# A change to a kernel

A Trainium2 kernel in raw Bass. Each change is traced through the code before it is run; then its result is given, and at the end why.

## The inputs

From the reference program:

~~~python
D_MODEL = 1024
BATCH = 1
SEQ = 256
DEPTH = 1
N_HEADS_A = 8
HEAD_DIM = 64
N_KV_GROUPS = 2
Q_PER_GROUP = N_HEADS_A // N_KV_GROUPS
D_ATTN = N_HEADS_A * HEAD_DIM
D_KV = N_KV_GROUPS * HEAD_DIM
CMP_BLOCK = 32
CMP_STRIDE = 16
CMP_HIDDEN = 256
SLC_BLOCK = 64
N_SELECT = 16
N_LOCAL = 2
WINDOW = 512
Q_CHUNK = 128
ATTN_SCALE = HEAD_DIM ** -0.5
NEG = -1e30
FORCE_SCORE = 1e4
D_RNN = D_MODEL
N_RNN_BLOCKS = 16
RNN_BLOCK = D_RNN // N_RNN_BLOCKS
CONV_WIDTH = 4
LRU_C = 8.0
D_FF = 4 * D_MODEL
EPS = 1e-6
IN_SIZES = (D_ATTN, D_KV, D_KV, D_KV, D_KV, D_KV, D_KV, N_HEADS_A * 3, D_RNN, D_RNN, D_MODEL, D_MODEL)
IN_SPLITS = tuple(int(v) for v in np.cumsum(IN_SIZES)[:-1])
D_IN = int(sum(IN_SIZES))
NA_HEADS = 8
NB_HEADS = 8
NB_KV_HEADS = 2
GRID_W = 64
NA_KH_MAX = 8
NA_KW = 16
WIN = 128
BLOCK = 128
ROPE_THETA = 10000.0
D_FF_2 = 2816
WIDTH_A = NA_HEADS * HEAD_DIM
WIDTH_BQ = NB_HEADS * HEAD_DIM
WIDTH_BKV = NB_KV_HEADS * HEAD_DIM
_drawn_inputs = setup_inputs
def setup_inputs(seed=0):
    out = dict(first_inputs(seed))
    for name, value in second_inputs(seed + 1).items():
        if name != "x":
            out[name + "_2"] = value
    return out
def setup_inputs(seed=0):
    import zlib
    import numpy as np
    out = dict(_drawn_inputs(seed))
    spreads = {}
    factors = {'norm1_w': 6.506,
     'cmp_pos_k': 8.0,
     'cmp_pos_v': 3.28,
     'conv_b': 3.733,
     'lru_b_a': 8.0,
     'lru_b_i': 8.0,
     'norm2_w': 2.992,
     'ffn1_norm_2': 6.591,
     'mix_norm_2': 8.0,
     'na_rpb_2': 6.469,
     'sink_logit_2': 8.0,
     'ffn2_norm_2': 7.382,
     'final_norm_2': 2.737}
    for name, (base, spread) in spreads.items():
        noise = np.random.default_rng([zlib.crc32(name.encode()), seed]).standard_normal(out[name].shape)
        drawn = base * np.exp(spread * noise) if base else spread * noise
        out[name] = __import__('jax').numpy.asarray(drawn.astype(out[name].dtype))
    for name, factor in factors.items():
        out[name] = (out[name] * factor).astype(out[name].dtype)
    return out
~~~

## The kernel

This version passes the check below. Parts that the changes do not touch are left out, as marked.

~~~python
from contextlib import ExitStack
import numpy as np
import concourse.bass as bass
from concourse import mybir
F32 = mybir.dt.float32
F32R = mybir.dt.float32r
ALU = mybir.AluOpType
ACT = mybir.ActivationFunctionType
AX_X = mybir.AxisListType.X
P = 128
T = 256
TT = T // P
D = 1024
KT = D // P
DH = 64
NH = 8
GR = 2
NC = 15
CH = 256
NPOS = 16
CW = 4
PW = 2048
R = 3
QSCALE = -(DH ** -0.5)
EPS = 1e-6
ROOT = D ** -0.5
BIG = 1e30
# ... lines 28 to 34 stand in the diff
ML_STEPS = 16
F1 = ML + 2 * ML_STEPS
# ... lines 37 to 45 left out
C_ID, C_MHALF, C_TRIU, C_ZERO, C_CAUS, C_PERM, C_CMP, C_VALID, C_NA, C_COS, C_SIN = (
# ... lines 47 to 52 left out
def constants():
# ... lines 54 to 59 left out
    for tt in range(TT):
# ... lines 61 to 72 left out
    half = DH // 2
# ... lines 74 to 78 left out
def build(nc, a, out):
    ctx = ExitStack()
    with ctx:
        def sb(name, shape, dt=F32):
            return ctx.enter_context(nc.sbuf_tensor(name, shape, dt))
        def sem(name):
            return ctx.enter_context(nc.semaphore(name))
        raw = sb("raw", [P, R, PW])
        wh = sb("wh", [P, R, PW], F32R)
        wl = sb("wl", [P, R, PW], F32R)
        actp = sb("actp", [P, 2, KT, T], F32R)
        acth, actl = actp[:, 0], actp[:, 1]
# ... lines 91 to 93 left out
        mrgl = sb("mrgl", [P, KT, T], F32R)
# ... lines 95 to 123 left out
        def carve(at, *shape):
            n = int(np.prod(shape))
            v = arena[:, at:at + n]
            names = "abcd"[:len(shape)]
            if len(shape) == 1:
                return v
            return v.rearrange("p (%s) -> p %s" % (" ".join(names), " ".join(names)),
                               **{k: s for k, s in zip(names, shape)})
        xrp = carve(0, KT, T + CW - 1)
        xc = carve(2080, KT, T)
        igx = carve(4128, KT, T)
        gru = carve(6176, KT, T)
        qT = carve(8224, 4, T)
# ... lines 137 to 143 stand in the diff
        atok = carve(14368, TT, NH * DH)
        flat = carve(4128, 2, NPOS * 2 * NC)
# ... lines 146 to 150 left out
        pcT = carve(8224, 4, P)
# ... lines 152 to 187 left out
        pair01 = ctx.enter_context(nc.psum_tensor("pair01", [P, 2, 512], F32))
        acc4 = ctx.enter_context(nc.psum_tensor("acc4", [P, 4, 512], F32))
        pair67 = ctx.enter_context(nc.psum_tensor("pair67", [P, 2, 512], F32))
        ps = [pair01[:, i, :] for i in range(2)] + [acc4[:, i, :] for i in range(4)] + [pair67[:, i, :] for i in range(2)]
        ident = cst[:, C_ID:C_ID + P]
# ... lines 193 to 207 left out
        nab_loaded = sem("nab_loaded")
        nab_ready = sem("nab_ready")
# ... lines 210 to 215 stand in the diff
        hi_ready = sem("hi_ready")
        lo_ready = sem("lo_ready")
        panel_done = sem("panel_done")
# ... lines 219 to 252 left out
        ks_evac = sem("ks_evac")
        kw_evac = sem("kw_evac")
        qst_hi = sem("qst_hi")
        qst_ready = sem("qst_ready")
        keys_ready = sem("keys_ready")
# ... lines 258 to 265 left out
        gates_ready = sem("gates_ready")
        hidt_ready = sem("hidt_ready")
# ... lines 268 to 274 stand in the diff
        sc_done = sem("sc_done")
        sc_read = sem("sc_read")
# ... lines 277 to 293 left out
        xr_evac = sem("xr_evac")
# ... lines 295 to 338 left out
        def pv(n, kt, dst):
            return dst[:, n % R, :].rearrange("p (k c) -> p k c", k=kt)
# ... lines 341 to 347 left out
        w_in, w_in2 = a["w_in"][0], a["w_in_2"][0]
        def up_src(w, col, width=256):
            return w[:, bass.ds(col, width)].rearrange("(k p) c -> p k c", p=P)
        def wide_src(w, u, col):
# ... lines 352 to 358 stand in the diff
        col2 = {}
        for u in range(2):
# ... lines 361 to 366 left out
        def _(sp):
            for tt in range(TT):
                sp.dma_start(xt[:, tt, :], a["x"][0, tt * P:(tt + 1) * P, :]).then_inc(x_loaded[tt], 16)
            sp.dma_start(cst[:, 0:C_FIRST], a["consts"][:, 0:C_FIRST]).then_inc(id_loaded, 16)
            sp.dma_start(vec[:, :], a["vectors"]).then_inc(vec_loaded, 16)
            def load(n, kt, src):
                if n >= R:
                    sp.wait_ge(lo_ready, n - R + 1)
                sp.dma_start(pv(n, kt, raw), src).then_inc(panel_loaded[n % R], 16)
            def load_in_loop(i, n, kt, src):
                sp.wait_ge(lo_ready, i * 6 + (n - R + 1))
                sp.dma_start(pv(n, kt, raw), src).then_inc(panel_loaded[n % R], 16)
# ... lines 379 to 388 left out
            for hf, loaded in enumerate((half_loaded, panel_loaded[0])):
                ks = slice(KT // 2 * hf, KT // 2 * (hf + 1))
                sp.dma_start(pv(0, KT, raw)[:, ks, :], up_src(w_in, col1[0])[:, ks, :]).then_inc(loaded, 16)
            for n in range(1, UPA):
                if n in CMPS:
                    name, u = ("cmp_k_w1", "cmp_v_w1")[CMPS.index(n) // 2], CMPS.index(n) % 2
                    load(n, KT, a[name][0, 1024 * u:1024 * (u + 1), :].rearrange("(k p) c -> p k c", p=P))
                elif n >= GB:
# ... lines 397 to 405 stand in the diff
            for u in range(4):
                load(UPR + u, 4, wide_src(a["w_up_rnn"][0], u, 0))
# ... lines 408 to 410 left out
            load(ML, KT, up_src(w1, 0))
            with sp.Fori(0, (ML_STEPS - 1) // 3) as i:
                for m in range(3):
                    n = ML + 1 + 2 * m
                    load_in_loop(i, n, KT, up_src(w1, i * 768 + 256 * (m + 1)))
# ... lines 416 to 430 left out
            for b in (0, 1, 3):
                tt, cs = half_row(b)
                sp.wait_ge(out_ready[b], 1)
                sp.dma_start(out[0, tt * P:(tt + 1) * P, cs], xs[:, tt, cs]).then_inc(stored, 16)
            sp.wait_ge(stored, 16 * 2 * TT)
        @block.gpsimd
        def _(pool):
# ... lines 438 to 446 left out
            def norm_root(r, weighted=False):
                for tt in range(TT):
                    t1, first, second = slice(tt, tt + 1), slice(2 * tt, 2 * tt + 1), slice(2 * tt + 1, 2 * tt + 2)
                    pool.wait_ge(ssq_ready, 4 * (r - 1) + order(r).index(2 * tt) + 1)
                    link(nc.gpsimd.tensor_scalar(part[:, t1], ssq[:, first], EPS, None, ALU.add))
                    pool.wait_ge(ssq_ready, 4 * (r - 1) + order(r).index(2 * tt + 1) + 1)
                    link(nc.gpsimd.tensor_tensor(var[:, t1], ssq[:, second], part[:, t1], ALU.add))
                    nc.gpsimd.tensor_tensor(rstd[:, t1], var[:, t1], mhalf[:, :], ALU.pow).then_inc(rstd_ready, 1)
                    if weighted:
                        pool.wait_ge(wsq_ready, order(r).index(2 * tt + 1) + 1)
# ... lines 457 to 472 left out
            for tt in range(TT):
                t1 = slice(tt, tt + 1)
                pool.wait_ge(left_squared, tt + 1)
                pool.wait_ge(right_squared, tt + 1)
# ... lines 477 to 483 stand in the diff
            pool.wait_ge(bd_zeroed, 1)
            for s, name in enumerate(("lru_w_a", "lru_w_i")):
                pairs = a[name][0].rearrange("(t e) i j -> e i t j", e=2)
                for e in range(2):
                    pool.dma_start(bd[DH * e:DH * (e + 1), :, s, DH * e:DH * (e + 1)], pairs[e]).then_inc(bd_loaded, 16)
# ... lines 489 to 495 left out
            pool.wait_ge(panel_done, ML)
# ... lines 497 to 502 left out
            for tt in range(TT):
                for i in range(4):
                    at = 4 * tt + i
                    for rr in range(2):
                        pool.wait_ge(panel_done, F1 + 3 + 2 * at + rr)
# ... lines 508 to 522 left out
            pool.wait_ge(panel_done, F2)
# ... lines 524 to 537 left out
        def own(odd):
            return slice(DH * odd, DH * odd + DH)
# ... lines 540 to 542 left out
        def head2(k):
            h = k % NH
            if k < NH:
                kh, kl = keys2(h // 4)
                return (qst[:, h, :], kh[:, h % 4, :], kl[:, h % 4, :],
                        [va[:, kt, DH * h:DH * (h + 1)] for kt in range(TT)])
            g = h // 4
            return (qst[:, h, :], mrgl[:, g, :], mrgl[:, GR + g, :],
                    [vbs[:, kt, g, :, :].rearrange("p s d -> p (s d)") for kt in range(TT)])
        def prob_of(k):
            return prob3 if k >= NH and k % 2 else prob2
        def spread_to(j):
            return ps[TURNED[0]][:, 0:T] if j == 3 else ps[3][:, 0:T]
        OUT_A = 5
        LOW, HIGH, LAST = (0, 1), (4, 5), (6, 7)
        GATE_BANKS = (HIGH, LOW)
        UPA_BANKS = (LAST, HIGH)
        UPR_BANKS = (LOW, LAST)
        GATE2_BANKS = (LAST, LOW)
        BR_BANKS = (LAST, LOW)
        MRG_BANKS = ((HIGH, LOW), ((2, 3), LAST))
        def places(slots):
            return {(QKV2 + at // 2, at % 2): k for k, at in enumerate(slots)}
# ... lines 566 to 571 left out
        def _(pe):
            def split(n):
                pe.wait_ge(lo_ready, n + 1)
            def three(out_, lh, ll, rh, rl, start, stop, **kw):
                nc.tensor.matmul(out_, lh, rh, start=start, stop=False, **kw)
                nc.tensor.matmul(out_, lh, rl, start=False, stop=False, **kw)
                return nc.tensor.matmul(out_, ll, rh, start=False, stop=stop, **kw)
            def feature_tile(n, kt, c, out_, ah, al):
                h, l = pv(n, kt, wh), pv(n, kt, wl)
                for k in range(kt):
                    last = three(out_, h[:, k, c * P:(c + 1) * P], l[:, k, c * P:(c + 1) * P],
                                 ah[:, k, :], al[:, k, :], k == 0, k == kt - 1)
                return last
# ... lines 585 to 616 left out
            def turn_part(j, b, ks):
                tt = b // 2
                src = xt if j else xs
                if j:
                    pe.wait_ge(x_summed, 4 * (j - 1) + BY_HALF.index(b) + 1)
# ... lines 622 to 631 left out
            def first_panel(n, outs, j):
# ... lines 633 to 658 left out
                last.then_inc(panel_done, 1)
# ... lines 660 to 707 left out
            def second_panel():
                h, l = pv(1, KT, wh), pv(1, KT, wl)
                pe.wait_ge(hi_ready, 2)
                for c in range(2):
                    cs, out_ = slice(c * P, (c + 1) * P), ps[1][:, c * T:(c + 1) * T]
# ... lines 713 to 724 left out
            def head_score(k):
                if k:
                    pe.wait_ge(masked, k)
                else:
                    pe.wait_ge(q_evac, 2)
                    pe.wait_ge(ks_evac, 1)
                    pe.wait_ge(kw_evac, 1)
                    pe.wait_ge(qst_ready, 2)
                    pe.wait_ge(keys_ready, 2)
# ... lines 734 to 752 left out
            def head_mix(k):
# ... lines 754 to 759 left out
                for e in range(2):
                    nc.tensor.matmul(ps[6][:, e * DH:(e + 1) * DH], probT[:, e * P:(e + 1) * P], vsw[:, 0, e, vs],
                                     start=True, stop=True)
                    for kt in range(TT):
                        c = (2 + 2 * e + kt) * P
                        m = nc.tensor.matmul(ps[6][:, (2 + e) * DH:(3 + e) * DH], probT[:, c:c + P], vsw[:, kt, e, vs],
                                             start=kt == 0, stop=kt == 1)
                m.then_inc(mixed, 1)
            def heads_between(n):
                if 0 <= n - HEADS - 3 < NH:
                    head_mix(n - HEADS - 3)
# ... lines 771 to 792 stand in the diff
                    pe.wait_ge(probT_ready, NH)
                elif n == GA + 2:
                    pe.wait_ge(gr_evac, 4)
                elif n == GB:
                    pe.wait_ge(ga_evac, 2)
                elif n == GB + 2:
                    pe.wait_ge(ga_evac, 4)
            opening_panel().then_inc(panel_done, 1)
            second_panel().then_inc(panel_done, 1)
            for n in range(KCVC, UPA):
                split(n)
                free_bank(n)
                if n in CMPS:
                    s, u = CMPS.index(n) // 2, CMPS.index(n) % 2
                    if n == CMPS[0]:
                        pe.wait_ge(flatl_ready, 1)
                    h, l = pv(n, KT, wh), pv(n, KT, wl)
                    for k in range(KT):
                        at = (u * KT + k) * 4 * NC
                        both = flat2[s][:, at:at + 4 * NC]
                        out_ = ps[7][0:4 * NC, s * CH:(s + 1) * CH]
                        nc.tensor.matmul(out_, both, h[:, k, :], start=u == 0 and k == 0, stop=False)
# ... lines 815 to 820 stand in the diff
                else:
                    for c in range(2):
                        m = feature_tile(n, KT, c, bank1(n)[:, c * T:(c + 1) * T], acth, actl)
# ... lines 824 to 830 stand in the diff
                        m = nc.tensor.matmul(ps[5][0:48, 0:T], gw2[:, k, :], actl[:, k, :], start=False, stop=k == KT - 1)
                    m.then_inc(gates_done, 1)
# ... lines 833 to 843 stand in the diff
                        m = nc.tensor.matmul(ps[5][:, tt * 24:(tt + 1) * 24], gatT[:, tt * P:(tt + 1) * P],
                                             cst[0:48, C_TWOG:C_TWOG + 24], start=True, stop=True)
# ... lines 846 to 908 left out
            for u in range(2):
# ... lines 910 to 912 left out
                token_panel(UPA + u, UPA_BANKS[u], midh, midl, 0, True, True).then_inc(panel_done, 1)
            pe.wait_ge(rnnl_ready, 2)
            for u in range(4):
# ... lines 916 to 920 left out
                token_panel(UPR + u, UPR_BANKS[u // 2], acth, actl, 4 * (u % 2), u % 2 == 0, u % 2 == 1).then_inc(panel_done, 1)
# ... lines 922 to 924 left out
            def project(n0, e, sg):
                for u in range(4):
                    split(n0 + u)
                    pe.wait_ge(mrgl_ready, 4 * e + max(u + 1, 2))
                    down(n0 + u, 2 * u, mrgh, mrgl, u == 0, u == 3,
                         (1, 4)[e] if u == 3 else None).then_inc(panel_done, 1)
# ... lines 931 to 935 left out
            def ffn_up(n, pair, summed=None, between=None):
# ... lines 937 to 940 left out
                m.then_inc(panel_done, 1)
            ffn_first(ML, FIRST2, 1)
            def mlp_steps(i):
                for m in range(3):
                    n = ML + 1 + 2 * m
                    pe.wait_ge(lo_ready, i * 6 + (n + 1))
                    first = m == 0 and type(i) is int
                    ffn_up(n, pair01, None if first else i * 6 + (2 * m + 1))
                    pe.wait_ge(lo_ready, i * 6 + (n + 2))
# ... lines 950 to 952 left out
                    down(n + 1, 2 * m, midh, midl, first, False).then_inc(panel_done, 1)
# ... lines 954 to 958 left out
            down(F1 - 1, 2 * ((ML_STEPS - 1) % 3), midh, midl, False, True, 2).then_inc(panel_done, 1)
# ... lines 960 to 965 left out
            def swiglu(n0, f0, j):
# ... lines 967 to 969 left out
                def steps(i, opens=False, closes=None):
                    for m in range(2):
                        n = n0 + 2 + 3 * m
                        for b, (read, r0) in enumerate(((ff_gate, f0 - F1_F), (ff_prod, f0))):
                            pe.wait_ge(lo_ready, i * 6 + (n + b + 1))
# ... lines 975 to 979 left out
                        pe.wait_ge(lo_ready, i * 6 + (n + 3))
# ... lines 981 to 984 left out
                        down(n + 2, 2 * m, midh, midl, first, False, closes=closes if m else None).then_inc(panel_done, 1)
# ... lines 986 to 993 left out
                down(n, 2 * ((FF_STEPS - 1) % 2), midh, midl, False, True,
                     3 if n0 == F1 else None).then_inc(panel_done, 1)
            swiglu(F1, F1_F, 2)
            def score2(k):
# ... lines 998 to 1004 left out
                for tt in range(TT):
                    out_, s = ps[2][:, tt * T:(tt + 1) * T], q[:, tt * P:(tt + 1) * P]
# ... lines 1007 to 1064 left out
            for n in range(QKV2 + 1, BR):
                split(n)
                free_bank2(n)
                if n in col2:
                    for c in range(2):
                        m = feature_tile(n, KT, c, ps[n % 2][:, c * T:(c + 1) * T], acth, actl)
                        if c == 1:
                            m.then_inc(panel_done, 1)
# ... lines 1073 to 1075 left out
                else:
                    u = (n - (VA2 if n < GA2 else GA2)) % 4
                    token_panel(n, GATE2_BANKS[u // 2], acth, actl, 4 * (u % 2), u % 2 == 0, u % 2 == 1,
                                lambda: heads2(n, 0)).then_inc(panel_done, 1)
# ... lines 1080 to 1093 left out
            for u in range(2):
                for br, (ah, al) in enumerate(((midh, midl), (acth, actl))):
# ... lines 1096 to 1101 left out
                    token_panel(BR + 2 * u + br, BR_BANKS[br], ah, al, 0, True, True).then_inc(panel_done, 1)
# ... lines 1103 to 1107 left out
        def _(act):
            ac = [0]
            def link(ins):
                ac[0] += 1
                ins.then_inc(act_chain, 1)
# ... lines 1113 to 1118 stand in the diff
            def hi_in_loop(i, n):
                if n < END:
                    act.wait_ge(panel_loaded[n % R], i * 32 + 16 * (n // R + 1))
                    act.wait_ge(panel_done, i * 6 + (n - R + 1))
                    nc.scalar.activation(wh[:, n % R, :], raw[:, n % R, :], ACT.Copy).then_inc(hi_ready, 1)
            def weighted_sum(r, b):
                tt, cs = half_row(b)
                act.wait_ge(y_ready, order(r).index(b) + 1)
                nc.scalar.activation(sqy[:, tt, cs], xs[:, tt, cs], ACT.Square, scale=ROOT,
                                     accum_out=wsq[:, b:b + 1]).then_inc(wsq_ready, 1)
            def square_sum(r, weighted=False, apart=False, halves=range(2 * TT)):
                for b in halves:
                    tt, cs = half_row(b)
                    act.wait_ge(x_summed, 4 * (r - 1) + order(r).index(b) + 1)
# ... lines 1133 to 1136 left out
            def norm_hi(j, v, ks=range(KT)):
# ... lines 1138 to 1141 left out
                for k in ks:
                    act.wait_ge(xs_turned, 4 * j + k // 2 + 1)
                    nc.scalar.activation(acth[:, k, :], ps[TURNED[k // 2]][:, (k % 2) * T:(k % 2 + 1) * T],
                                         ACT.Copy, scale=norm_col(j, v, k)).then_inc(acth_ready, 1)
# ... lines 1146 to 1155 left out
            for tt in range(TT):
                act.wait_ge(rstd_ready, tt + 1)
                nc.scalar.activation(xs[:, tt, 0:512], xt[:, tt, 0:512], ACT.Copy, scale=rstd[:, tt:tt + 1]).then_inc(xs_left, 1)
            norm_hi(0, V_N1, range(KT // 2))
            act.wait_ge(panel_loaded[0], 16)
            nc.scalar.activation(wh[:, 0, PW // 2:PW], raw[:, 0, PW // 2:PW], ACT.Copy).then_inc(hi_ready, 1)
# ... lines 1162 to 1165 left out
            def done(n):
                act.wait_ge(panel_done, n + 1)
            def queries_hi(src, u):
# ... lines 1169 to 1179 stand in the diff
                for i, (c0, c1) in enumerate(((0, P), (P, 2 * P), (2 * P, 4 * P), (4 * P, 6 * P))):
                    m = nc.scalar.activation(prob[:, c0:c1], prob[:, c0:c1], ACT.Exp, scale=-1.0,
# ... lines 1182 to 1197 left out
            def head_copy(k):
# ... lines 1199 to 1201 left out
                nc.scalar.activation(probT[:, :], acc4[:, 2:4, :].rearrange("p b c -> p (b c)")[:, 0:768],
                                     ACT.Copy).then_inc(probT_ready, 1)
            def merge_hi(e, u):
                act.wait_ge(mrg_turned, 2 * e + u + 1)
                for i in range(2):
                    nc.scalar.activation(mrgh[:, 4 * u + 2 * i:4 * u + 2 * i + 2, :].rearrange("p a t -> p (a t)"),
                                         ps[MRG_BANKS[e][u][i]][:, :], ACT.Copy, scale=0.5).then_inc(mrgh_ready, 1)
            for n in range(ML):
                if n in (UPR + 3, WO + 1):
                    merge_hi(0, int(n == WO + 1))
                if n in (Q + 1, Q + 2):
                    u = n - Q - 1
                    done(n - 1)
                    bank = FIRST2 if u == 0 else ps[1][:, :].rearrange("p (a t) -> p a t", t=T)
                    nc.scalar.activation(qT[:, 2 * u:2 * u + 2, :], bank, ACT.Copy, scale=QSCALE).then_inc(q_evac, 1)
# ... lines 1217 to 1225 stand in the diff
                hi(n + 2)
                if n == CONV + 2:
                    lru_gates(0)
                k = n - HEADS - 1
# ... lines 1230 to 1233 left out
                if n == Q + 2:
# ... lines 1235 to 1237 left out
                    nc.scalar.activation(gw2[:, :, 0:24], gwr[:, :, :], ACT.Copy).then_inc(gw_hi, 1)
                if n == KCVC + 1:
# ... lines 1240 to 1253 stand in the diff
                    nc.scalar.activation(gates[:, :, :, :].rearrange("p t h b -> p (t h b)"), ps[5][:, 0:48], ACT.Tanh,
                                         scale=0.5).then_inc(gates_act, 1)
                if n == CHAIN:
                    done(CHAIN - 1)
                    nc.scalar.activation(hidt[0:4 * NC, :], ps[7][0:4 * NC, :], ACT.Copy).then_inc(hidt_ready, 1)
# ... lines 1259 to 1261 left out
                                         ACT.Gelu_apprx_tanh).then_inc(hid_ready, 1)
                if n - 1 in XRS:
# ... lines 1264 to 1270 stand in the diff
                if GRP < n <= GRP + 4:
                    u = n - GRP - 1
                    done(n - 1)
                    nc.scalar.activation(gru[:, 2 * u:2 * u + 2, :].rearrange("p a t -> p (a t)"), ps[(n - 1) % 2][:, :],
                                         ACT.Copy).then_inc(gr_evac, 1)
                for g0, sg, ev in ((GA, sga, ga_evac), (GB, sgb, gb_evac)):
                    if n in (g0 + 2, g0 + 4):
                        u = (n - g0) // 2 - 1
                        done(n - 1)
                        if g0 == GB and u == 0:
                            act.wait_ge(lru_done, KT)
                        for tt in range(TT):
                            nc.scalar.activation(sg[:, tt, 512 * u:512 * (u + 1)], ps[GATE_BANKS[u][tt]][:, :],
                                                 ACT.Tanh, scale=0.5).then_inc(ev, 1)
# ... lines 1285 to 1294 left out
                if n == GB + 2:
                    act.wait_ge(atok_turned, 1)
                    nc.scalar.activation(midh[:, 0:4, :].rearrange("p k t -> p (k t)"),
                                         pair67[:, :, :].rearrange("p b c -> p (b c)"), ACT.Copy).then_inc(midh_ready, 1)
                if n == UPA:
                    done(UPA - 1)
                    for hf in range(2):
                        act.wait_ge(rnn_ready, hf + 1)
                        nc.scalar.activation(acth[:, 4 * hf:4 * hf + 4, :], gru[:, 4 * hf:4 * hf + 4, :],
                                             ACT.Copy).then_inc(rnnh_ready, 1)
# ... lines 1305 to 1313 left out
            with act.Fori(0, (ML_STEPS - 1) // 3) as i:
                for m in range(3):
                    n = ML + 1 + 2 * m
                    act.wait_ge(panel_done, i * 6 + (n + 1))
# ... lines 1318 to 1322 left out
            def first_gate(n0):
                done(n0)
                nc.scalar.activation(ffr, pair01[:, :, 0:T], ACT.Copy).then_inc(gate_copied, 1)
            def swiglu(n0, f0):
# ... lines 1327 to 1337 left out
                def two_steps(i, last):
                    for m in range(2):
                        n = n0 + 2 + 3 * m
                        act.wait_ge(panel_done, i * 6 + (n + 1))
# ... lines 1342 to 1345 left out
                        act.wait_ge(panel_done, i * 6 + (n + 2))
# ... lines 1347 to 1362 left out
            def copy2(k):
# ... lines 1364 to 1366 left out
                nc.scalar.activation(to, ps[3][:, :], ACT.Copy).then_inc(probT_ready, 1)
            def low_rows(k):
                act.wait_ge(mixed, NH + k + 1)
                act.wait_ge(normed, NH + k)
                nc.scalar.activation(ylow[0:DH, :], ps[4][DH:2 * DH, 0:T], ACT.Copy).then_inc(ylow_ready, 1)
# ... lines 1372 to 1395 left out
            def out_hi(dst, i, bank, count):
                act.wait_ge(atok_turned, count)
                nc.scalar.activation(dst[:, 2 * i:2 * i + 2, :].rearrange("p k t -> p (k t)"), ps[bank][:, :],
                                     ACT.Copy).then_inc(midh_ready, 1)
            def gates2(n):
                for g0, sg, ev in ((GA2, sga2, ga_evac), (GB2, sgb2, gb_evac)):
                    if n in (g0 + 2, g0 + 4):
# ... lines 1403 to 1409 left out
                        for tt in range(TT):
                            nc.scalar.activation(sg[:, tt, 512 * u:512 * (u + 1)], ps[GATE2_BANKS[u][tt]][:, :], ACT.Tanh,
                                                 scale=hrstd[:, tt:tt + 1]).then_inc(ev, 1)
            for n in range(QKV2, F2):
# ... lines 1414 to 1416 left out
                if n == BR:
                    done(BR - 1)
                    for i in range(2):
                        act.wait_ge(normed, 2 * NH + 4 * i + 4)
                        nc.scalar.activation(acth[:, 2 * i:2 * i + 2, :], ybT[:, 2 * i:2 * i + 2, :], ACT.Copy).then_inc(midh_ready, 1)
# ... lines 1422 to 1424 left out
                if n - 1 in KA2:
                    u = KA2.index(n - 1)
                    act.wait_ge(ka_evac, u + 1)
                    for odd in range(2):
                        for half in range(2):
                            nc.scalar.activation(parity(keys2(u)[0][own(half)], 0, odd), kaT[own(odd), 2 * u:2 * u + 2, :],
                                                 ACT.Copy).then_inc(kst_hi, 1)
# ... lines 1432 to 1462 left out
                if n == QB + 1:
                    act.wait_ge(vb_turned, 1)
                    nc.scalar.activation(vbs[:, :, :, 0, :], ps[OUT_A][:, 0:T].rearrange("p (k g d) -> p k g d", k=TT, g=GR),
                                         ACT.Copy).then_inc(vbh_ready, 1)
# ... lines 1467 to 1480 left out
            def result(b, ys):
# ... lines 1482 to 1487 left out
                nc.scalar.activation(xs[:, tt, cs], xs[:, tt, cs], ACT.Copy, scale=rstd[:, tt:tt + 1]).then_inc(out_ready[b], 1)
# ... lines 1489 to 1500 left out
        def _(dve):
# ... lines 1502 to 1506 left out
            def lo(n):
                dve.wait_ge(hi_ready, n + 1)
                nc.vector.tensor_tensor(wl[:, n % R, :], raw[:, n % R, :], wh[:, n % R, :].bitcast(F32),
                                        ALU.subtract).then_inc(lo_ready, 1)
            def lo_in_loop(i, n):
                dve.wait_ge(hi_ready, i * 6 + (n + 1))
                nc.vector.tensor_tensor(wl[:, n % R, :], raw[:, n % R, :], wh[:, n % R, :].bitcast(F32),
                                        ALU.subtract).then_inc(lo_ready, 1)
# ... lines 1515 to 1531 left out
            def done(n):
                dve.wait_ge(panel_done, n + 1)
# ... lines 1534 to 1539 left out
            for tt in range(TT):
                dve.wait_ge(rstd_ready, tt + 1)
                nc.vector.tensor_scalar(xs[:, tt, 512:D], xt[:, tt, 512:D], rstd[:, tt:tt + 1], None, ALU.mult).then_inc(xs_right, 1)
                if tt == 0:
                    dve.wait_ge(half_loaded, 16)
                    nc.vector.tensor_copy(wh[:, 0, 0:PW // 2], raw[:, 0, 0:PW // 2]).then_inc(half_hi, 1)
# ... lines 1546 to 1553 left out
            nc.vector.tensor_tensor(wl[:, 0, PW // 2:PW], raw[:, 0, PW // 2:PW], wh[:, 0, PW // 2:PW].bitcast(F32),
                                    ALU.subtract).then_inc(lo_ready, 1)
# ... lines 1556 to 1576 left out
            def masked_min(out_, scores, mask, o, i, start=3e38):
                return nc.vector.tensor_tensor_reduce(out=out_, in0=scores, in1=mask, scale=1.0, scalar=start,
                                                      op0=ALU.add, op1=ALU.min, accum_out=nmax[:, o, i:i + 1])
            def queries_lo(src, u, at):
                dve.wait_ge(qst_hi, at)
                for odd in range(2):
                    m = nc.vector.tensor_tensor(parity(qst[own(1 - odd)], u, odd), src[own(odd), 2 * u:2 * u + 2, :],
                                                parity(qst[own(odd)], u, odd).bitcast(F32), ALU.subtract)
                m.then_inc(qst_ready, 1)
            def keys_lo(b, e):
# ... lines 1587 to 1599 stand in the diff
                for e in range(2):
                    masked_min(prob[:, e * P:(e + 1) * P], ps[2][:, e * P:(e + 1) * P], cst[:, C_CAUS:C_CAUS + P], o, e)
# ... lines 1602 to 1621 left out
            def conv(t):
                dve.wait_ge(xr_evac, t // 2 + 1)
# ... lines 1624 to 1650 left out
            def merge_tok_lo(e, u):
                for i in range(2):
                    at = 4 * u + 2 * i
                    dve.wait_ge(mrgh_ready, 4 * e + 2 * u + i + 1)
# ... lines 1655 to 1661 stand in the diff
                if n == KCVC + 1:
                    done(KCVC)
                    for s in range(2):
                        for l in range(2):
                            for g in range(GR):
                                first = ps[KCVC % 2][DH * g:DH * (g + 1), s * T + l:s * T + l + 1]
                                win = bass.AP(first.tensor, first.offset, [first.ap[0], [2, NPOS], [16, NC]])
                                dst = flat[DH * l:DH * (l + 1), s, :].rearrange("p (j g n) -> p j g n", g=GR, n=NC)[:, :, g, :]
                                pos = vec[DH * l:DH * (l + 1), V_PK + NPOS * s:V_PK + NPOS * (s + 1)]
                                m = nc.vector.tensor_tensor(dst, win, pos.unsqueeze(2).broadcast_to([DH, NPOS, NC]), ALU.add)
# ... lines 1672 to 1679 left out
                if n in (UPA + 1, UPA + 2):
                    done(n - 1)
                    for tt in range(TT):
                        gate_tok_a(sga, n - UPA - 1, tt, ps[UPA_BANKS[n - UPA - 1][tt]][:, :])
                if n in (UPR + 2, UPR + 4):
                    u = (n - UPR) // 2 - 1
                    done(n - 1)
                    if u == 0:
                        dve.wait_ge(upa_evac, 4)
                    for tt in range(TT):
# ... lines 1690 to 1699 stand in the diff
                if n == Q:
                    queries_lo(qT, 0, 1)
# ... lines 1702 to 1704 left out
                if n == KCVC + 1:
                    dve.wait_ge(gw_hi, 1)
                    nc.vector.tensor_tensor(gw2[:, :, 24:48], gwr[:, :, :], gw2[:, :, 0:24].bitcast(F32), ALU.subtract).then_inc(gw_lo, 1)
                if n == KCVC + 1:
                    for s in range(2):
# ... lines 1710 to 1716 stand in the diff
                    flat_gates = gates[:, :, :, :].rearrange("p t h b -> p (t h b)")
                    nc.vector.tensor_scalar(flat_gates, flat_gates, 0.5, 0.5, ALU.mult, ALU.add).then_inc(gates_ready, 1)
                    dve.wait_ge(gates_ready, 1)
                    dve.wait_ge(padded, 1)
                if n == CHAIN + 2:
                    dve.wait_ge(ckv_done, 1)
                    link(nc.vector.memset(vblk[:, :, :, :], 0.0))
                    for half in range(2):
                        nc.vector.tensor_copy(kcd[DH * half:DH * (half + 1), :, NC * half:NC * (half + 1)],
# ... lines 1726 to 1968 left out
            for n in range(QKV2, F2):
# ... lines 1970 to 1972 left out
                if n - 1 in (*QA2, QB, QB + 1):
                    done(n - 1)
                    dst, ev, u = ((qaT, qa_evac, QA2.index(n - 1)) if n - 1 < QB else (qbT, qb_evac, n - 1 - QB))
                    nc.vector.scalar_tensor_tensor(dst[:, 2 * u:2 * u + 2, :], bank, QSCALE, bc2, ALU.mult,
                                                   ALU.mult).then_inc(ev, 1)
                if n - 1 in KA2:
# ... lines 1979 to 1983 left out
                    for odd in range(2):
                        for half in range(2):
                            dve.wait_ge(kst_hi, 4 * u + 2 * odd + (1 + odd if half == 0 else 2))
# ... lines 1987 to 2006 left out
                if n == BR:
                    for i in range(2):
                        dve.wait_ge(midh_ready, 3 + i + 1)
                        nc.vector.tensor_tensor(actl[:, 2 * i:2 * i + 2, :], ybT[:, 2 * i:2 * i + 2, :],
                                                acth[:, 2 * i:2 * i + 2, :].bitcast(F32), ALU.subtract).then_inc(midl_ready, 1)
# ... lines 2012 to 2100 left out
~~~

## The check

Each version is built for the chip and then run in the instruction-level simulator with its race detector on. The run must end, and the outputs must be finite and agree with the reference within bounds. A version can fail by a data race, a semaphore race, a deadlock, NaN or inf, wrong values, a read of memory that it has not written, or a refusal by the build. The simulator fills memory that was never written with NaN and refuses most reads of bytes that still belong to an earlier tile. The race detector takes semaphore waits and drains, with what follows from them, as order. Queue order serves between TensorE's matmuls and transposes, except in the row-tile case below; on another engine it does not order a compute instruction's write after an earlier compute instruction's read, whatever the distance. It also counts as data races, when nothing orders them, two engines on one PSUM bank and 32-partition quadrant, reads included; two matmuls from different row tiles of one tiling mode into one bank and quadrant; and two Pool instructions in which different Q7 cores both read or both write the same 16 partitions, the cores being counted from each operand's start partition. A wait on an engine's compute instruction covers its earlier compute instructions. Most reads of SBUF or PSUM bytes last written under another tensor's name are refused, padding included.

## Change 1, to the kernel above

~~~diff
--- before.py
+++ after.py
@@ -28,7 +28,7 @@
 GS = 32
 WARM = 9
 RING = 4
-Q, KCVC, KSVS, KWVW, HEADS, GRP, GA, GB = 0, 2, 3, 4, 5, 13, 17, 21
+Q, KCVC, KSKW, VSVW, HEADS, GRP, GA, GB = 0, 2, 3, 4, 5, 13, 17, 21
 XRS, CMPS = (5, 7, 9, 11), (6, 8, 10, 12)
 CONV, CHAIN = 12, 13
 UPA, UPR, WO, ML = 25, 27, 31, 35
@@ -137,7 +137,6 @@
         vsw = carve(10272, TT, 2, P)
         probs = [carve(10784, 768), carve(9248, 768)]
         probT = carve(11552, 768)
-        vT = carve(9248, 2, T)
         sga = carve(10272, TT, D)
         bd = carve(12320, KT, 2, P)
         sgb = carve(12320, TT, D)
@@ -210,6 +209,7 @@
         sink_ready = sem("sink_ready")
         padded = sem("padded")
         panel_loaded = [sem(f"panel_loaded{s}") for s in range(R)]
+        piece_loaded = sem("piece_loaded")
         half_loaded = sem("half_loaded")
         half_hi = sem("half_hi")
         half_lo = sem("half_lo")
@@ -268,7 +268,6 @@
         hid_turned = sem("hid_turned")
         hid_ready = sem("hid_ready")
         gates_turned = sem("gates_turned")
-        v_turned = sem("v_turned")
         v_ready = sem("v_ready")
         ckv_done = sem("ckv_done")
         ckv_ready = sem("ckv_ready")
@@ -352,7 +351,7 @@
             return w[bass.ds(512 * (u % 2), 512), bass.ds(col + 512 * (u // 2), 512)].rearrange("(k p) c -> p k c", p=P)
         def down_src(w, row):
             return w[bass.ds(row, 256), :].rearrange("(k p) c -> p k c", p=P)
-        col1 = {Q: 0, Q + 1: 256, KCVC: 512, KSVS: 768, KWVW: 1024}
+        col1 = {Q: 0, Q + 1: 256, KCVC: 512}
         for u in range(4):
             col1[XRS[u]] = 1304 + 256 * u
             col1[GRP + u] = 2328 + 256 * u
@@ -397,9 +396,14 @@
                     load(n, 4, wide_src(w_in, n - GB, 4376))
                 elif n >= GA:
                     load(n, 4, wide_src(w_in, n - GA, 3352))
+                elif n in (KSKW, VSVW):
+                    kv = up_src(w_in, 768, 512).rearrange("p k (e s c) -> p k e s c", e=2, s=2)[:, :, :, n - KSKW, :]
+                    sp.wait_ge(lo_ready, n - R + 1)
+                    for e, loaded in enumerate((piece_loaded, panel_loaded[n % R])):
+                        sp.dma_start(pv(n, KT, raw)[:, :, e * P:(e + 1) * P], kv[:, :, e, :]).then_inc(loaded, 16)
                 else:
                     load(n, KT, up_src(w_in, col1[n]))
-                if n == KWVW:
+                if n == VSVW:
                     sp.dma_start(cst[:, C_FIRST:], a["consts"][:, C_FIRST:]).then_inc(cst_loaded, 16)
             for u in range(2):
                 load(UPA + u, 4, up_src(a["w_up_attn"][0], 512 * u, 512))
@@ -477,7 +481,7 @@
                 link(nc.gpsimd.tensor_tensor(var[:, t1], ssq[:, 2 * tt:2 * tt + 1], ssq[:, 2 * tt + 1:2 * tt + 2], ALU.add))
                 nc.gpsimd.tensor_tensor(rstd[:, t1], var[:, t1], mhalf[:, :], ALU.pow).then_inc(rstd_ready, 1)
             pool.dma_start(gwr[:, :, :], w_in[:, 1280:1304].rearrange("(k p) c -> p k c", p=P)).then_inc(gw_loaded, 16)
-            pool.wait_ge(panel_done, KWVW + 1)
+            pool.wait_ge(panel_done, VSVW + 1)
             for s, name in enumerate(("cmp_k_w2", "cmp_v_w2")):
                 pool.dma_start(cw2[:, s, :, :], a[name][0].rearrange("(c p) d -> p c d", p=P)).then_inc(small_loaded, 16)
             pool.dma_start(nsink[:, :], a["sink_logit_2"][0:1, :].broadcast_to([P, NH])).then_inc(small_loaded, 16)
@@ -771,22 +775,20 @@
                 if 0 <= n - HEADS - 2 < NH:
                     head_turn(n - HEADS - 2)
             def bank1(n):
-                return ps[1 - XRS.index(n) % 2] if n in XRS else ps[n % 2]
+                return ps[XRS.index(n) % 2] if n in XRS else ps[n % 2]
             def free_bank(n):
-                if n in (KCVC, KSVS):
+                if n in (KCVC, KSKW):
                     pe.wait_ge(q_evac, n - 1)
-                elif n == KWVW:
+                elif n == XRS[0]:
                     pe.wait_ge(flat_ready, 2)
-                elif n == XRS[0]:
+                elif n == XRS[1]:
                     pe.wait_ge(ks_evac, 1)
-                    pe.wait_ge(keys_ready, 1)
-                elif n == XRS[1]:
                     pe.wait_ge(kw_evac, 1)
                     pe.wait_ge(keys_ready, 2)
                 elif n in XRS:
                     pe.wait_ge(xr_evac, XRS.index(n) - 1)
                 elif n in (GRP, GRP + 1):
-                    pe.wait_ge(xr_evac, n - GRP + 3)
+                    pe.wait_ge(xr_evac, 4)
                 elif n in (GRP + 2, GRP + 3):
                     pe.wait_ge(gr_evac, n - GRP - 1)
                 elif n == GA:
@@ -815,6 +817,12 @@
                         m = nc.tensor.matmul(out_, both, l[:, k, :], start=False, stop=u == 1 and k == KT - 1)
                         if k == KT // 2 - 1:
                             heads_between(n)
+                elif n == VSVW:
+                    h, l = pv(n, KT, wh), pv(n, KT, wl)
+                    for tt in range(TT):
+                        for k in range(KT):
+                            m = three(ps[6][:, tt * T:(tt + 1) * T], acth[:, k, tt * P:(tt + 1) * P],
+                                      actl[:, k, tt * P:(tt + 1) * P], h[:, k, :], l[:, k, :], k == 0, k == KT - 1)
                 elif n >= GA:
                     u = (n - GA) % 4
                     m = token_panel(n, GATE_BANKS[u // 2], acth, actl, 4 * (u % 2), u % 2 == 0, u % 2 == 1)
@@ -824,7 +832,7 @@
                         if c == 0:
                             heads_between(n)
                 m.then_inc(panel_done, 1)
-                if n == KWVW:
+                if n == VSVW:
                     pe.wait_ge(gw_lo, 1)
                     for k in range(KT):
                         nc.tensor.matmul(ps[5][0:48, 0:T], gw2[:, k, :], acth[:, k, :], start=k == 0, stop=False)
@@ -833,11 +841,6 @@
                 if HEADS <= n < HEADS + NH:
                     head_score(n - HEADS)
                 if n == HEADS:
-                    for e in range(2):
-                        for tt in range(TT):
-                            m = nc.tensor.transpose(ps[6][:, (2 * tt + e) * P:(2 * tt + e + 1) * P],
-                                                    vT[:, e, tt * P:(tt + 1) * P], ident)
-                    m.then_inc(v_turned, 1)
                     pe.wait_ge(gates_copied, 1)
                     pe.wait_ge(cst_loaded, 16)
                     for tt in range(TT):
@@ -1113,6 +1116,8 @@
                 act.wait_ge(act_chain, ac[0])
             def hi(n):
                 act.wait_ge(panel_loaded[n % R], 16 * (n // R + 1))
+                if n in (KSKW, VSVW):
+                    act.wait_ge(piece_loaded, 16 * (n - KSKW + 1))
                 if n >= R:
                     act.wait_ge(panel_done, n - R + 1)
                 nc.scalar.activation(wh[:, n % R, :], raw[:, n % R, :], ACT.Copy).then_inc(hi_ready, 1)
@@ -1169,11 +1174,12 @@
                 for odd in range(2):
                     m = nc.scalar.activation(parity(qst[own(odd)], u, odd), src[own(odd), 2 * u:2 * u + 2, :], ACT.Copy)
                 m.then_inc(qst_hi, 1)
-            def keys_values(b, e, ev):
+            def keys_hi(b, e, ev):
                 for g in range(GR):
                     for half in range(2):
-                        nc.scalar.activation(mrgl[DH * half:DH * (half + 1), 2 * g + e, :], b[DH * g:DH * (g + 1), 0:T], ACT.Copy)
-                nc.scalar.activation(vT[:, e, :], b[:, T:2 * T], ACT.Copy).then_inc(ev, 1)
+                        m = nc.scalar.activation(mrgl[DH * half:DH * (half + 1), 2 * g + e, :],
+                                                 b[DH * g:DH * (g + 1), e * T:(e + 1) * T], ACT.Copy)
+                m.then_inc(ev, 1)
             def head_exp(k):
                 act.wait_ge(masked, k + 1)
                 o, prob = k % RING, probs[k % 2]
@@ -1217,9 +1223,8 @@
                     if u == 0:
                         act.wait_ge(q_evac, 1)
                         queries_hi(qT, 0)
-                if n == KWVW + 1:
-                    done(KWVW)
-                    keys_values(ps[KWVW % 2], 1, kw_evac)
+                if n == VSVW + 1:
+                    keys_hi(ps[KSKW % 2], 1, kw_evac)
                 if n == CHAIN + 6:
                     act.wait_ge(pc_turned, 1)
                     nc.scalar.activation(pcT[:, :, :].rearrange("p a q -> p (a q)"), ps[7][:, :], ACT.Copy).then_inc(pcT_ready, 1)
@@ -1240,14 +1245,14 @@
                     act.wait_ge(flat_ready, 2)
                     for s in range(2):
                         nc.scalar.activation(flat_part(s, 0), flat_in(s), ACT.Copy).then_inc(flath_ready, 1)
-                if n == KSVS + 1:
-                    done(KSVS)
-                    keys_values(ps[KSVS % 2], 0, ks_evac)
-                if n == KWVW + 1:
+                if n == KSKW + 1:
+                    done(KSKW)
+                    keys_hi(ps[KSKW % 2], 0, ks_evac)
+                if n == VSVW + 1:
                     act.wait_ge(gates_done, 1)
                     nc.scalar.activation(gatT[:, :], ps[5][0:48, 0:T], ACT.Copy).then_inc(gates_copied, 1)
                 if n == HEADS + 1:
-                    act.wait_ge(v_turned, 1)
+                    done(VSVW)
                     nc.scalar.activation(vsw[:, :, :, :].rearrange("p t e c -> p (t e c)"), ps[6][:, :],
                                          ACT.Copy).then_inc(v_ready, 1)
                     act.wait_ge(gates_turned, 1)
@@ -1264,7 +1269,7 @@
                     u = XRS.index(n - 1)
                     done(n - 1)
                     nc.scalar.activation(xrp[:, 2 * u:2 * u + 2, CW - 1:CW - 1 + T],
-                                         ps[1 - u % 2][:, :].rearrange("p (a t) -> p a t", a=2), ACT.Copy).then_inc(xr_evac, 1)
+                                         ps[u % 2][:, :].rearrange("p (a t) -> p a t", a=2), ACT.Copy).then_inc(xr_evac, 1)
                 if n == CHAIN + 5:
                     act.wait_ge(sc_shifted, 1)
                     nc.scalar.activation(pc[:, :, :, 0:NC], pc[:, :, :, 0:NC], ACT.Exp, scale=-1.0).then_inc(sc_exped, 1)
@@ -1587,13 +1592,11 @@
                 dve.wait_ge((ks_evac, kw_evac)[e], 1)
                 for g in range(GR):
                     for half in range(2):
-                        m = nc.vector.tensor_tensor(mrgl[own(half), 4 + 2 * g + e, :], b[own(g), 0:T],
+                        m = nc.vector.tensor_tensor(mrgl[own(half), 4 + 2 * g + e, :], b[own(g), e * T:(e + 1) * T],
                                                     mrgl[own(g), 2 * g + e, :].bitcast(F32), ALU.subtract)
                 m.then_inc(keys_ready, 1)
             def head_mask(k):
                 dve.wait_ge(scored, k + 1)
-                if k == 1:
-                    dve.wait_ge(v_turned, 1)
                 if k > 1:
                     dve.wait_ge(turned, k - 1)
                 o, prob = k % RING, probs[k % 2]
@@ -1655,7 +1658,7 @@
                     nc.vector.scalar_tensor_tensor(mrgl[:, at:at + 2, :].rearrange("p a t -> p (a t)"), ps[MRG_BANKS[e][u][i]][:, :], 0.5,
                                                    mrgh[:, at:at + 2, :].rearrange("p a t -> p (a t)").bitcast(F32),
                                                    ALU.mult, ALU.subtract).then_inc(mrgl_ready, 1)
-            split_at = {KCVC: [], KSVS: [KWVW], KWVW: [], KWVW + 1: [KWVW + 2, KWVW + 3]}
+            split_at = {KCVC: [], KSKW: [VSVW], VSVW: [], VSVW + 1: [VSVW + 2, VSVW + 3]}
             for n in range(ML):
                 if n == HEADS:
                     dve.wait_ge(cst_loaded, 16)
@@ -1690,10 +1693,10 @@
                         gate_tok_b(sga, sgb, u, tt, ps[UPR_BANKS[u][tt]][:, :], 0)
                 if n in (UPR + 3, WO + 1):
                     merge_tok_lo(0, int(n == WO + 1))
-                if n == KSVS + 1:
-                    keys_lo(ps[KSVS % 2], 0)
-                if n == KWVW + 1:
-                    keys_lo(ps[KWVW % 2], 1)
+                if n == KSKW + 1:
+                    keys_lo(ps[KSKW % 2], 0)
+                if n == VSVW + 1:
+                    keys_lo(ps[KSKW % 2], 1)
                 for m in split_at.get(n, [n + 2]):
                     if m <= ML:
                         lo(m)
@@ -1710,7 +1713,7 @@
                         dve.wait_ge(flath_ready, s + 1)
                         m = nc.vector.tensor_tensor(flat_part(s, 1), flat_in(s), flat_part(s, 0).bitcast(F32), ALU.subtract)
                     m.then_inc(flatl_ready, 1)
-                    lo(KWVW + 1)
+                    lo(VSVW + 1)
                     queries_lo(qT, 1, 2)
                 if n == HEADS + 1:
                     dve.wait_ge(gates_act, 1)
~~~

### Trace

1. The hunks, in order:
- Names: KSVS, KWVW become KSKW=3, VSVW=4.
- The `vT` carve at 9248 goes.
- `piece_loaded` is added and `v_turned` goes.
- `col1` loses panels 3 and 4.
- SP loads panels 3 and 4 as two DMAs each, the e=0 piece on `piece_loaded` and the e=1 piece on `panel_loaded[n % R]`; the cst load follows VSVW.
- The Pool wait is renamed.
- `bank1` for XRS flips, and `free_bank` waits change.
- PE computes VSVW token-major into ps[6]; the gates follow VSVW; the transposes go.
- ACT `hi` gains a `piece_loaded` wait. `keys_hi` replaces `keys_values` and reads b at e*T. At n=5 it reads `ps[KSKW % 2]` with no `done`. vsw waits `done(VSVW)`. The xr evacuation bank flips.
- DVE `keys_lo` reads at e*T, `head_mask` loses a wait, and both `keys_lo` calls use ps[1].

2. Columns. Offsets from IN_SIZES are kc 512, vc 640, ks 768, vs 896, kw 1024, vw 1152. The view `p k (e s c)` over 768..1279, with s = n-3, gives ks and kw for panel 3, and vs and vw for panel 4. Pieces land at raw columns 0:128 and 128:256 of each k, so all 256 columns are filled. Values are right.

3. Slots. Panel 3 uses slot 0 and panel 4 slot 1. Both wait `lo_ready >= n - R + 1`, which is 1 and 2. `panel_loaded[0]` reaches 32 with the e=1 piece of panel 3, and `hi(3)` waits 16*(3//3+1)=32. For panel 4, `panel_loaded[1]` also reaches 32. These counts agree: a slot's next load follows the lo that follows the hi that waited.

4. Does `piece_loaded` have the same protection? Two DMAs increment it: panel 3's e=0 piece and panel 4's e=0 piece. ACT waits 16 in `hi(3)` and 32 in `hi(4)`. That the first wait belongs to panel 3 alone would follow if panel 4's DMA were issued after that wait. Panel 4's only wait is `lo_ready >= 2`, which lo(1) supplies. lo(1) needs `hi_ready >= 2`, from hi(1), and nothing from hi(3). `hi(3)` itself also waits `panel_done >= 1`, the opening panel, so it may run well after lo(1).

5. By hand: lo(0) done, SP issues piece 3a (piece_loaded) and 3b (panel_loaded[0]). lo(1) done, SP issues 4a (piece_loaded) and 4b (panel_loaded[1]). Four DMAs can be in flight. The Trainium skill's DMA page says that completion is not FIFO per issuing engine. It also says that two DMAs in flight on one semaphore can pass a wait on mixed increments, and advises one semaphore per in-flight slot. Part of 4a and part of 3a can make 16. The `panel_loaded[0]` wait counts 3b's increments, not 3a's. So the suspicion is that the wait for 16 can be met by different increments, and that hi(3) can read raw slot 0 before 3a lands. The second wait, 32, is the total and is sound. The other printed loads keep apart: `x_loaded[tt]`, `half_loaded` beside `panel_loaded[0]`, `id_loaded`, `vec_loaded`, `cst_loaded`.

6. Could a later line order 4a after hi(3)? The SP branch holds exactly one wait before the two `dma_start` calls, and panel 3's branch has none after its own. Nothing there waits for hi_ready 4 or piece_loaded. The suspicion stands.

7. Bank ps[1] and the two key halves. At ACT n=4, `done(KSKW)` is followed by `keys_hi(ps[KSKW % 2], 0, ks_evac)`. At n=5 the early block runs `keys_hi(ps[KSKW % 2], 1, kw_evac)`, whose removed `done(KWVW)` was its only wait. In between ACT has the n=4 `gates` and chain tests, all false, and no printed wait on `keys_ready`. DVE at n=4 runs `keys_lo(ps[KSKW % 2], 0)`, released by `ks_evac >= 1`, and reads ps[1] columns 0:256 on all partitions. ACT reads ps[1] columns 256:512 directly after signalling ks_evac. Is anything ordering these? ACT's next wait is on `gates_done`, after its second read. PE's XRS[1] wait on keys_ready 2 comes too late. So ACT and DVE both read bank 1, same quadrants, unordered. The PSUM page of the Trainium skill counts read against read as a collision, disjoint columns included. This is a fault, a data race. Before the change the two pairs sat in ps[1] and ps[0], so it did not arise.

8. Bank reuse by PE. KCVC is in ps[0]. XRS[0]=5 now writes ps[0] after `flat_ready >= 2`, the position add that reads that bank. XRS[1]=7 writes ps[1] after ks_evac, kw_evac and keys_ready 2. XRS[2]=9 takes ps[0] after xr_evac 1, and XRS[3]=11 takes ps[1] after xr_evac 2. GRP=13 takes ps[1] and GRP+1 takes ps[0], both after xr_evac 4. The evacuation reads `ps[u % 2]`, matching. ACT reaches xr_evac 4 at n=12, after done(11), so no cycle arises.

9. VSVW in ps[6]. Each tt writes 256 columns: lhsT is acth[:, k, tt*P:...] with 128 columns, rhs h[:, k, :] with 256, so out is [128, 256] of tokens by (e, c). vsw is (TT, 2, P), the same layout as `ps[6][:, :]` flattened. Group tt=0 is closed before tt=1 starts in the bank, so the bits cleared by the second start do no harm. By n=4 PE has passed `q_evac >= 2`. ACT's `done(VSVW)` covers both groups, as the increment is on the last matmul. The first mix into ps[6] is at n = HEADS+3; its v_ready wait, if any, is in left-out lines, while vsw's writer precedes later ACT work.

10. Removed `v_turned` wait in `head_mask(1)`: probs[1] is carved at 9248 and overlapped vT. With vT gone there is no reader to protect. Head 1's mask writes 9248..10015 beyond qT's end at 9248 (8224+1024). That closes.

11. Deadlock check: hi(3) and hi(4) waits are reachable because SP issues the pieces on lo_ready 1 and 2. The gates at VSVW need gw_lo, from DVE n=3, as before. `head_score(0)` needs kw_evac, from ACT n=5, which needs hi(6) at ACT n=4; hi(6) waits panel_done 4, already reached by then. No cycle.

12. Weighing. One fault and one suspicion stand. If the suspicion is right, the wait `piece_loaded >= 16` in hi(3) can be met by panel 4's DMA, and it is met first in the run. The ACT against DVE reads of ps[1] come after panel 3 is multiplied. The race of these reads follows from missing order in the printed lines. The forecast is a semaphore race at `piece_loaded`, with the PSUM bank conflict as the next most likely report.

Verdict before the run: it fails with a semaphore race (chance of passing: 4 in 100).

### Result

The version failed with a data race.

~~~text
PsumBankConflict: PSUM bank conflict (core 0): DVE READ(pair01) and the earlier Activation READ(pair01) both use PSUM bank 1, partitions 0-31, and nothing orders them: the earlier instruction is Activation instruction #35 and engine DVE is only synchronized with Activation instructions through #33.
Prior Instruction I-5399 : ACT Activation out=[dt.float32r@mrgl_set+131328:[[2048, 64], [1, 256]]] in=[dt.float32@pair01_set+768:[[1024, 64], [1, 256]], 0, 1, 0] func=ActivationFunctionType.Copy 
Current Instruction I-6473 : DVE TensorTensor wait:S[ks_evac]>=1 out=[dt.float32r@mrgl_set+1024:[[2048, 64], [1, 256]]] in=[dt.float32@pair01_set+512:[[1024, 64], [1, 256]], dt.float32@mrgl_set:[[2048, 64], [1, 256]]] op=AluOpType.subtract 
~~~

## Trying a fix

Step 7 found it: Activation #35 reads pair01 element 768, the e=1 half, while the DVE subtract reads 512, synchronized only through #33. ACT's second `keys_hi` needs `keys_ready >= 1`. For step 4's suspicion, panel 4's pieces wait for `hi(3)` too.

~~~diff
--- before.py
+++ after.py
@@ -400,4 +400,6 @@
                     kv = up_src(w_in, 768, 512).rearrange("p k (e s c) -> p k e s c", e=2, s=2)[:, :, :, n - KSKW, :]
                     sp.wait_ge(lo_ready, n - R + 1)
+                    if n == VSVW:
+                        sp.wait_ge(hi_ready, VSVW)
                     for e, loaded in enumerate((piece_loaded, panel_loaded[n % R])):
                         sp.dma_start(pv(n, KT, raw)[:, :, e * P:(e + 1) * P], kv[:, :, e, :]).then_inc(loaded, 16)
@@ -1225,4 +1227,5 @@
                         queries_hi(qT, 0)
                 if n == VSVW + 1:
+                    act.wait_ge(keys_ready, 1)
                     keys_hi(ps[KSKW % 2], 1, kw_evac)
                 if n == CHAIN + 6:
~~~

The reads of bank 1 now alternate: ACT, DVE, ACT, DVE, by `ks_evac`, `keys_ready` 1 and `kw_evac`. Panel 4's increments of `piece_loaded` follow the wait in `hi(3)`, because `hi_ready >= 4` does. No semaphore is added. The new waits could only deadlock if DVE's n=4 work or `hi(3)` needed something later, and no printed line does. A hidden fault in the moved banks or in ps[6] remains the main risk. Chance of passing: 85 in 100.

The patched version passed the check.

The run confirms both waits together: no report and no deadlock; the patched version was not run on a chip. The fault is cured, but ACT's kw copies no longer overlap DVE's ks subtraction, and panel 4's pieces wait until panel 3 has landed and been copied. The `hi_ready` wait holds back 4b as well. No run tested the `piece_loaded` hunk alone.

## Why change 1 failed

The rule that decides is in the check's text: two engines on one PSUM bank and quadrant without order are a race, reads included. Before the change the key pairs lay in `ps[1]` and `ps[0]`, so the second copy was in another bank. A chip would be harmed when the reads overlap: the Trainium skill's PSUM page measures ScalarE-read against VectorE-read, disjoint columns too, as an error that mostly comes with wrong data.

The trace in hindsight. Step 12 went wrong: it put `piece_loaded` first because it "is met first in the run". It assumed that the detector reports that race when `hi(3)` waits. The run passed that point and reported the bank conflict, and why it stayed silent is not shown. Step 7 already had a conflict that no printed wait orders on any schedule.

The suspicion of steps 4 to 6 rests on the printed lines, which order 4a's increments neither after the wait in `hi(3)` nor after the increments that this wait should count. The calls of `hi(1)` and `lo(1)` are left out, and the failing run passed both waits on `piece_loaded` without a report. In the patched version 4a's increments come after the wait in `hi(3)`, through `hi_ready`.

Step 5 says too much of the other printed loads: on Pool, four DMAs share `bd_loaded` and three share `small_loaded` with no wait between them, and the waits on these two are in left-out lines.

Step 7 has one slip: ACT's next wait after the kw copies is not on `gates_done`. `hi(n + 2)` comes first in the n=5 trip, so `hi(7)` waits on `panel_loaded[1]` and `panel_done` before it. Both waits follow the second read, so the finding is unchanged.

Step 11 is also loose: `hi(6)` comes before `done(KSKW)` in ACT's n=4 trip, so `panel_done` 4 is not "already reached" but waited for there. No cycle follows.

To carry over. When a change packs two results into one PSUM bank and quadrant, check whether one engine's signal after the first half releases a second engine while the first goes on to the other half. Judge such a pair, and a shared DMA semaphore as well, by what orders the two sides; which of two unordered pairs is reported first is a separate question.
